# A change to a kernel

A Trainium2 kernel in Tile for eight cores. Each change is traced through the code before it is run; then its result is given, and at the end why.

## The inputs

From the reference program:

~~~python
D_MODEL = 2048
BATCH = 1
SEQ = 256
DEPTH = 2
ATTN_WIDTH = D_MODEL // 2
DIFF_HEAD_DIM = 64
DIFF_HEADS = ATTN_WIDTH // (2 * DIFF_HEAD_DIM)
S5_WIDTH = D_MODEL // 2
S5_GROUP = 16
S5_GROUPS = S5_WIDTH // S5_GROUP
S5_STATE = 64
IN_WIDTH = 3 * ATTN_WIDTH + S5_WIDTH
MIX_WIDTH = ATTN_WIDTH + S5_WIDTH
Q_BLOCK = 128
RWKV_HEAD = 64
RWKV_HEADS = D_MODEL // RWKV_HEAD
DECAY_LORA = 96
AAA_LORA = 96
GATE_LORA = 256
D_FF = -(-8 * D_MODEL // (3 * 256)) * 256
N_EVEN = (DEPTH + 1) // 2
N_ODD = DEPTH // 2
RMS_EPS = 1e-6
GN_EPS = 64e-5
F32 = jnp.float32
kernel_name = "hybrid_diffattn_s5_rwkv7_sandwich"
~~~

The reference program's inputs, by name, type and shape, before any split over the cores:

~~~text
x: bfloat16 [1, 256, 2048]
norm_gains: bfloat16 [2, 4, 2048]
ev_w_in: bfloat16 [1, 2048, 4096]
ev_lambda_qk: bfloat16 [1, 4, 64]
ev_attn_subln: bfloat16 [1, 128]
ev_s5_lambda_re: bfloat16 [1, 64, 64]
ev_s5_lambda_im: bfloat16 [1, 64, 64]
ev_s5_log_dt: bfloat16 [1, 64]
ev_s5_b_re: bfloat16 [1, 64, 64, 16]
ev_s5_b_im: bfloat16 [1, 64, 64, 16]
ev_s5_c_re: bfloat16 [1, 64, 16, 64]
ev_s5_c_im: bfloat16 [1, 64, 16, 64]
ev_s5_d: bfloat16 [1, 64, 16]
ev_s5_w_glu: bfloat16 [1, 1024, 1024]
ev_w_out: bfloat16 [1, 2048, 2048]
od_mu: bfloat16 [1, 6, 2048]
od_w_r: bfloat16 [1, 2048, 2048]
od_w_k: bfloat16 [1, 2048, 2048]
od_w_v: bfloat16 [1, 2048, 2048]
od_w0: bfloat16 [1, 2048]
od_w1: bfloat16 [1, 2048, 96]
od_w2: bfloat16 [1, 96, 2048]
od_a0: bfloat16 [1, 2048]
od_a1: bfloat16 [1, 2048, 96]
od_a2: bfloat16 [1, 96, 2048]
od_g1: bfloat16 [1, 2048, 256]
od_g2: bfloat16 [1, 256, 2048]
od_k_k: bfloat16 [1, 2048]
od_k_a: bfloat16 [1, 2048]
od_r_k: bfloat16 [1, 32, 64]
od_ln_w: bfloat16 [1, 2048]
od_ln_b: bfloat16 [1, 2048]
od_w_o: bfloat16 [1, 2048, 2048]
ffn_w_gate: bfloat16 [2, 2048, 5632]
ffn_w_up: bfloat16 [2, 2048, 5632]
ffn_w_down: bfloat16 [2, 5632, 2048]
~~~

## The kernel

This version passes the check below. Parts that the changes do not touch are left out, as marked.

~~~python
import math
import numpy as np
from concourse import mybir, bass
from concourse.kernels.custom_comms.mesh import tile_mesh_allgather_device, tile_mesh_alltoall_device
BF = mybir.dt.bfloat16
F32 = mybir.dt.float32
I32 = mybir.dt.int32
U8 = mybir.dt.uint8
ALU = mybir.AluOpType
AF = mybir.ActivationFunctionType
AX = mybir.AxisListType
G8 = [list(range(8))]
C8 = ("core_a", "core_b", "hbm")
NH = 1
TT = 32 // NH
D = 2048
NF = 16
DECAY = math.exp(-0.5)
CEN = DECAY * 64.0
MAGIC = 12582912.0
def input_shard_spec():
    return {
        "ev_s5_lambda_re": (None, C8, None),
        "ev_s5_lambda_im": (None, C8, None),
        "ev_s5_log_dt": (None, C8),
        "ev_s5_b_re": (None, C8, None, None),
        "ev_s5_b_im": (None, C8, None, None),
# ... lines 28 to 33 left out
        "od_w_v": (None, None, C8),
        "od_w0": (None, C8),
        "od_w2": (None, None, C8),
        "od_a0": (None, C8),
        "od_a2": (None, None, C8),
        "od_g2": (None, None, C8),
        "od_k_k": (None, C8),
        "od_k_a": (None, C8),
        "od_r_k": (None, C8, None),
        "od_ln_w": (None, C8),
        "od_ln_b": (None, C8),
        "od_w_o": (None, C8, None),
        "ffn_w_gate": (None, None, C8),
# ... lines 47 to 49 left out
def kernel(tc, ins, outs):
    nc = tc.nc
    V, S, P, T, SY = nc.vector, nc.scalar, nc.gpsimd, nc.tensor, nc.sync
    out = outs[0]
    pid_sp = SY.partition_id()
    pid_v = V.partition_id()
    wp_cm = tc.sbuf_pool(name="wp", bufs=1)
    wp = wp_cm.__enter__()
    ps_cm = tc.psum_pool(name="ps", bufs=8)
    ps = ps_cm.__enter__()
    cp_cm = tc.sbuf_pool(name="cp", bufs=1)
    cp = cp_cm.__enter__()
    mx_cm = tc.sbuf_pool(name="mx", bufs=1)
    mx = mx_cm.__enter__()
    def pst(shape, dt=F32):
        t = ps.tile([128, 512], F32, tag="ps", name="ps")
        v = t[:]
        if dt == BF:
            v = v.bitcast(BF)
        n = 1
        for s in shape[1:]:
            n *= s
        v = v[: shape[0], :n]
        if len(shape) == 3:
            v = v.rearrange("p (a b) -> p a b", a=shape[1])
        elif len(shape) == 4:
            v = v.rearrange("p (a b c) -> p a b c", a=shape[1], b=shape[2])
        return v
    def sb(shape, dt, name, pool=None, **kw):
        return (pool or wp).tile(shape, dt, name=name, **kw)
    def lastb(ap, n):
        return ap.unsqueeze(len(ap.shape)).to_broadcast([*ap.shape, n])
    def midb(ap, n, axis=1):
        shp = list(ap.shape)
        shp.insert(axis, n)
        return ap.unsqueeze(axis).to_broadcast(shp)
    x = ins["x"][0]
    xt = sb([128, 2, D], BF, "xt", mx, tag="xtc")
    for n in range(2):
        (SY if n == 0 else S).dma_start(out=xt[:, n, :], in_=x[128 * n:128 * (n + 1), :])
    gmat = sb([128, 128], BF, "gmat")
    SY.dma_start(out=gmat[:], in_=ins["norm_gains"].rearrange("l j (f p) -> (l j f) p", p=128))
    w_in = sb([128, NF, 4, 128], BF, "w_in", mx)
    wi = ins["ev_w_in"][0]
    for j in (3, 0, 1, 2):
        for q in range(4):
            SY.dma_start(
                out=w_in[:, 4 * q:4 * q + 4, j, :],
                in_=wi[512 * q:512 * (q + 1), bass.ds(pid_sp * 128 + 1024 * j, 128)].rearrange("(f p) c -> p f c", p=128),
            )
    vec = sb([24, 128], BF, "vec")
    for r0, ap in (
        (0, ins["ev_s5_lambda_re"].rearrange("o g p -> o (g p)")),
        (4, ins["ev_s5_lambda_im"].rearrange("o g p -> o (g p)")),
        (8, ins["ev_s5_d"].rearrange("o g p -> o (g p)")),
        (9, ins["ev_attn_subln"]),
        (10, ins["od_w0"]),
        (12, ins["od_a0"]),
        (14, ins["od_k_k"]),
        (16, ins["od_k_a"]),
        (18, ins["od_ln_w"]),
        (20, ins["od_ln_b"]),
        (22, ins["od_r_k"].rearrange("o g p -> o (g p)")),
    ):
        v = ap.rearrange("o (r q) -> (o r) q", q=128)
        S.dma_start(out=vec[r0:r0 + v.shape[0], :], in_=v)
    mumat = sb([96, 128], BF, "mumat")
    S.dma_start(out=mumat[:], in_=ins["od_mu"].rearrange("o j (f p) -> (o j f) p", p=128))
    ldt = sb([4, 2], BF, "ldt")
    S.dma_start(out=ldt[:], in_=ins["ev_s5_log_dt"].rearrange("o (i h) -> (o i) h", h=2))
    bsm = sb([128, 2, 4, 16], BF, "bsm")
    csm = sb([128, 2, 64], BF, "csm")
    for k, nm in enumerate(("re", "im")):
        S.dma_start(out=bsm[:, k], in_=ins["ev_s5_b_" + nm][0].rearrange("(i g) p h -> (g p) i h", g=2))
        S.dma_start(out=csm[:, k], in_=ins["ev_s5_c_" + nm][0].rearrange("g h p -> (g h) p"))
    lq = sb([128, 4, 64], BF, "lq")
    S.dma_start(out=lq[:], in_=ins["ev_lambda_qk"][0].partition_broadcast(128))
    slope_tab = nc.inline_tensor(
        np.repeat(np.exp2(-np.arange(1, 9, dtype=np.float32)), 128).reshape(8, 128).astype(np.float32), name="slope_tab")
    slope = sb([128, 1], F32, "slope")
    SY.dma_start(out=slope[:], in_=slope_tab[bass.ds(pid_sp, 1), :].rearrange("o (p u) -> (o p) u", u=1))
    w_glu = sb([128, 8, 128], BF, "w_glu", mx)
    SY.dma_start(out=w_glu[:], in_=ins["ev_s5_w_glu"][0].rearrange("(r p) c -> p r c", p=128))
    w_out = sb([128, 2, D], BF, "w_out", mx)
    for k in range(2):
        SY.dma_start(out=w_out[:, k, :], in_=ins["ev_w_out"][0][bass.ds(pid_sp * 128 + 1024 * k, 128), :])
    def load_ffn(l):
        gu, dn = [], []
        for q in range(4):
            t = sb([128, 4, 2, 704], BF, f"gu{q}", tag=f"gu{q}")
            for k, nm in enumerate(("ffn_w_gate", "ffn_w_up")):
                SY.dma_start(out=t[:, :, k, :], in_=ins[nm][l, 512 * q:512 * (q + 1), :].rearrange("(f p) c -> p f c", p=128))
            gu.append(t)
        for q in range(3):
            t = sb([128, 2, D], BF, f"dn{q}", tag=f"dn{q}")
            if q < 2:
                SY.dma_start(out=t[:], in_=ins["ffn_w_down"][l, 256 * q:256 * (q + 1), :].rearrange("(k p) c -> p k c", p=128))
            else:
                SY.dma_start(out=t[:, 0, :], in_=ins["ffn_w_down"][l, 512:640, :])
                SY.dma_start(out=t[:64, 1, :], in_=ins["ffn_w_down"][l, 640:704, :])
            dn.append(t)
        return gu, dn
    ffn0 = load_ffn(0)
    ident = sb([128, 128], BF, "ident")
    identf = sb([128, 128], F32, "identf")
    ones = sb([128, 128], BF, "ones")
    onesf = sb([128, 128], F32, "onesf")
    V.memset(identf[:], 1.0)
    P.affine_select(out=identf[:], in_=identf[:], pattern=[[-1, 128]], compare_op=ALU.is_equal, fill=0.0, base=0, channel_multiplier=1)
    V.tensor_copy(ident[:], identf[:])
    V.memset(ones[:], 1.0)
    V.memset(onesf[:], 1.0)
    bones = sb([128, 128], BF, "bones")
    V.memset(bones[:], 0.0)
    V.memset(bones[0:64, 0:64], 1.0)
    V.memset(bones[64:128, 64:128], 1.0)
    hpi = sb([128, 1], F32, "hpi")
    V.memset(hpi[:], math.pi / 2)
    eps = {}
    for k, v in (("rms", 1e-6), ("sub", 1e-5), ("gn", 64e-5)):
        eps[k] = sb([128, 1], F32, "eps_" + k)
        V.memset(eps[k][:], v)
    def rsqrt(o, i, scale, e):
        S.activation(o, i, AF.Sqrt, scale=scale, bias=eps[e][:])
        V.reciprocal(o, o)
    m256 = sb([128, 2, 128], BF, "m256")
    V.memset(m256[:], 1.0)
    P.affine_select(out=m256[:, 0, :], in_=m256[:, 0, :], pattern=[[1, 128]], compare_op=ALU.is_gt, fill=0.0, base=0, channel_multiplier=-1)
    P.affine_select(out=m256[:, 1, :], in_=m256[:, 1, :], pattern=[[1, 128]], compare_op=ALU.is_ge, fill=0.0, base=0, channel_multiplier=-1)
    lvT, lvN = [], []
    for b in (1, 2, 4, 8, 16, 32, 64):
        nb = 128 // (2 * b)
        mi = []
        for tr in range(2):
            mf = sb([128, 128], F32, "lvf", cp, tag="mg")
            V.memset(mf[:], 1.0)
            mv = mf[:].rearrange("p (g u c) -> p g u c", g=nb, u=2)
            keep = 1 - tr
            V.memset(mv[:, :, 1 - keep, :], 0.0)
            lo = 0 if keep == 1 else b
            m3 = mf[:].rearrange("p (g c) -> p g c", g=nb)
            P.affine_select(out=m3, in_=m3, pattern=[[-2 * b, nb], [0, 2 * b]], compare_op=ALU.is_ge, fill=0.0, base=-lo, channel_multiplier=1)
            P.affine_select(out=m3, in_=m3, pattern=[[2 * b, nb], [0, 2 * b]], compare_op=ALU.is_ge, fill=0.0, base=lo + b - 1, channel_multiplier=-1)
            mu8 = sb([128, 128], I32 if False else mybir.dt.uint16, f"lv{b}_{tr}")
            V.tensor_copy(mu8[:], mf[:])
            mi.append(mu8)
        lvT.append(mi[0])
        lvN.append(mi[1])
    gains = sb([128, 2, 4, NF], F32, "gains")
    p_ = pst([128, 128], BF)
    T.transpose(p_, gmat[:], ident[:])
    V.tensor_copy(gains[:].rearrange("p l j f -> p (l j f)"), p_)
    mu = sb([128, 6, NF], F32, "mu")
    p_ = pst([128, 96], BF)
    T.transpose(p_, mumat[:], ident[:96, :96])
    V.tensor_copy(mu[:].rearrange("p j f -> p (j f)"), p_)
    pv = sb([128, 24], F32, "pv")
    p_ = pst([128, 24], BF)
    T.transpose(p_, vec[:], ident[:24, :24])
    V.tensor_copy(pv[:], p_)
    ldtb = sb([4, 2, 64], BF, "ldtb")
    V.tensor_copy(ldtb[:], lastb(ldt[:], 64))
    dts = sb([128, 4], F32, "dts")
    p_ = pst([128, 4], BF)
    T.transpose(p_, ldtb[:].rearrange("a b c -> a (b c)"), ident[:4, :4])
    S.activation(dts[:], p_, AF.Exp)
    lprod = sb([128, 2, 64], F32, "lprod")
    lsum = sb([128, 2], F32, "lsum")
    lexp = sb([128, 2], F32, "lexp")
    nlam = sb([128, 1], F32, "nlam")
    lq4 = lq[:].rearrange("p (a b) d -> p a b d", b=2)
    V.tensor_mul(lprod[:], lq4[:, :, 0, :], lq4[:, :, 1, :])
    V.reduce_sum(lsum[:], lprod[:], axis=AX.X)
    S.activation(lexp[:], lsum[:], AF.Exp)
    V.tensor_sub(nlam[:], lexp[:, 1:2], lexp[:, 0:1])
    V.tensor_scalar_add(nlam[:], nlam[:], -0.2)
    subl = sb([128, 1], F32, "subl")
    V.tensor_scalar_mul(subl[:], pv[:, 9:10], 0.8)
    disti = sb([128, 2, 256], I32, "disti", mx, tag="pe")
    abias = sb([128, 2, 256], F32, "abias", mx)
    P.iota(disti[:], pattern=[[-128, 2], [1, 256]], base=0, channel_multiplier=-1)
    V.tensor_scalar(abias[:], disti[:], slope[:], None, op0=ALU.mult)
    P.affine_select(out=abias[:], in_=abias[:], pattern=[[128, 2], [-1, 256]], compare_op=ALU.is_ge, fill=-1e30, base=0, channel_multiplier=1)
    lr = sb([128, 4], F32, "lr")
    li = pv[:, 4:8]
    V.tensor_scalar_min(lr[:], pv[:, 0:4], -1e-4)
    mag = sb([128, 4], F32, "mag")
    tmp4 = sb([128, 4], F32, "tmp4")
    V.tensor_mul(tmp4[:], lr[:], dts[:])
    S.activation(mag[:], tmp4[:], AF.Exp)
    phr = sb([128, 4], F32, "phr")
    rnd4 = sb([128, 4], F32, "rnd4")
    V.tensor_mul(phr[:], li, dts[:])
    V.tensor_scalar_mul(phr[:], phr[:], 1.0 / (2 * math.pi))
    V.tensor_scalar(rnd4[:], phr[:], MAGIC, -MAGIC, op0=ALU.add, op1=ALU.add)
    V.tensor_sub(phr[:], phr[:], rnd4[:])
    tabs = sb([128, 2, 4, 256], BF, "tabs", mx)
    ioti = sb([128, 256], I32, "ioti", mx)
    iotf = sb([128, 256], F32, "iotf", mx)
    phs = sb([128, 4, 256], F32, "phs", mx, tag="phs")
    phr_r = sb([128, 4, 256], F32, "phr_r", mx, tag="phr")
    P.iota(ioti[:], pattern=[[1, 256]], base=0, channel_multiplier=0)
    V.tensor_copy(iotf[:], ioti[:])
    for i in range(4):
# ... lines 254 to 256 left out
    TWO_PI = 6.283185
    cs4 = sb([128, 2, 4], F32, "cs4")
    ab4 = sb([128, 4], F32, "ab4")
    S.activation(cs4[:, 1, :], phr[:], AF.Sin, scale=TWO_PI)
    S.activation(ab4[:], phr[:], AF.Abs)
    S.activation(cs4[:, 0, :], ab4[:], AF.Sin, scale=-TWO_PI, bias=hpi[:])
    S.activation(tabs[:, 1], phs[:], AF.Sin, scale=TWO_PI)
    S.activation(phr_r[:], phs[:], AF.Abs)
    S.activation(tabs[:, 0], phr_r[:], AF.Sin, scale=-TWO_PI, bias=hpi[:])
    abr = sb([128, 2, 4], F32, "abr")
    V.tensor_mul(abr[:], cs4[:], midb(mag[:], 2))
# ... lines 268 to 283 left out
    bt1 = sb([128, 4, 16], F32, "bt1")
    V.tensor_mul(bb[:, 0], bsm[:, 0], lastb(fre[:, 0], 16))
    V.tensor_mul(bt1[:], bsm[:, 1], lastb(fre[:, 1], 16))
    V.tensor_sub(bb[:, 0], bb[:, 0], bt1[:])
    V.tensor_mul(bb[:, 1], bsm[:, 1], lastb(fre[:, 0], 16))
    bt2 = sb([128, 4, 16], F32, "bt2")
    V.tensor_mul(bt2[:], bsm[:, 0], lastb(fre[:, 1], 16))
    V.tensor_add(bb[:, 1], bb[:, 1], bt2[:])
    BT = sb([128, 2, 4, 128], BF, "BT", mx)
    CT = sb([128, 3, 4, 128], BF, "CT", mx)
    for k in range(2):
        bd = sb([128, 4, 8, 16], BF, f"bd{k}", mx)
        V.memset(bd[:], 0.0)
        for i in range(4):
            for hh in range(2):
                V.tensor_copy(bd[64 * hh:64 * hh + 64, i, 2 * i + hh, :], bb[64 * hh:64 * hh + 64, k, i, :])
        p_ = pst([128, 4, 128], BF)
        for i in range(4):
            T.transpose(p_[:, i, :], bd[:, i].rearrange("p a b -> p (a b)"), ident[:])
        V.tensor_copy(BT[:, k], p_)
        cd = sb([128, 8, 64], BF, f"cd{k}", mx)
        V.tensor_copy(cd[:], midb(csm[:, k], 8))
        P.affine_select(out=cd[:], in_=cd[:], pattern=[[-16, 8], [0, 64]], compare_op=ALU.is_ge, fill=0.0, base=0, channel_multiplier=1)
        P.affine_select(out=cd[:], in_=cd[:], pattern=[[16, 8], [0, 64]], compare_op=ALU.is_ge, fill=0.0, base=15, channel_multiplier=-1)
        p_ = pst([128, 4, 128], BF)
        for i in range(4):
            T.transpose(p_[:, i, :], cd[:, 2 * i:2 * i + 2, :].rearrange("p a b -> p (a b)"), ident[:])
        if k == 0:
            V.tensor_copy(CT[:, 0], p_)
            V.tensor_scalar_mul(CT[:, 1], p_, -1.0)
        else:
            V.tensor_scalar_mul(CT[:, 2], p_, -1.0)
    ssq = sb([128, 2], F32, "ssq")
    junk = sb([128, D], BF, "junk", mx, tag="jnk")
    for n in range(2):
        S.activation(junk[:], xt[:, n, :], AF.Square, accum_out=ssq[:, n:n + 1])
    rstd_p = sb([128, 2], F32, "rstd_p")
    rsqrt(rstd_p[:], ssq[:], 1.0 / D, "rms")
    rbc = sb([128, 256], F32, "rbc", mx, tag="rbc")
    for n in range(2):
        dg = sb([128, 128], F32, f"dg{n}", mx)
        V.tensor_scalar(dg[:], identf[:], rstd_p[:, n:n + 1], None, op0=ALU.mult)
        p_ = pst([128, 128])
        T.matmul(p_, lhsT=onesf[:], rhs=dg[:], start=True, stop=True)
        V.tensor_copy(rbc[:, 128 * n:128 * n + 128], p_)
    xT = sb([128, NF, 256], BF, "xT", mx)
    for q in range(4):
        p_ = pst([128, 4, 256], BF)
        for k in range(4):
            f = 4 * q + k
            for n in range(2):
                T.transpose(p_[:, k, 128 * n:128 * n + 128], xt[:, n, 128 * f:128 * f + 128], ident[:])
        if q % 2:
            V.tensor_tensor(xT[:, 4 * q:4 * q + 4, :], p_, lastb(gains[:, 0, 0, 4 * q:4 * q + 4], 256), op=ALU.mult)
        else:
            for k in range(4):
                f = 4 * q + k
                S.activation(xT[:, f, :], p_[:, k, :], AF.Copy, scale=gains[:, 0, 0, f:f + 1])
    xo32 = sb([32, D], BF, "xo32", mx, tag="xo3")
    SY.dma_start(out=xo32[:], in_=x[bass.ds(pid_sp * 32, 32), :])
    xo = [sb([128, NF, TT], F32, f"xo{h}") for h in range(NH)]
    p_ = pst([128, NF, 32], BF)
    for f in range(NF):
        T.transpose(p_[:, f, :], xo32[:, 128 * f:128 * f + 128], ident[:32, :32])
    for h in range(NH):
        V.tensor_copy(xo[h][:], p_[:, :, TT * h:TT * h + TT])
    def proj(j):
        p = pst([128, 256])
        for f in range(NF):
            T.matmul(p, lhsT=w_in[:, f, j, :], rhs=xT[:, f, :], start=(f == 0), stop=(f == NF - 1))
        return p
    uT = sb([128, 256], BF, "uT", mx)
    qT = sb([128, 256], BF, "qT", mx)
    kT = sb([128, 256], BF, "kT", mx)
    va = sb([128, 2, 128], BF, "va", mx)
    V.tensor_mul(uT[:], proj(3), rbc[:])
    V.tensor_mul(qT[:], proj(0), rbc[:])
    V.tensor_mul(kT[:], proj(1), rbc[:])
    for n in range(2):
        p = pst([128, 128])
        for f in range(NF):
            T.matmul(p, lhsT=xT[:, f, 128 * n:128 * n + 128], rhs=w_in[:, f, 2, :], start=(f == 0), stop=(f == NF - 1))
        V.tensor_scalar(va[:, n, :], p, rstd_p[:, n:n + 1], None, op0=ALU.mult)
    zz = sb([128, 2, 4, 256], BF, "zz", mx, tag="phr")
    zin = sb([128, 2, 4, 256], BF, "zin", mx, tag="phs")
    xc = sb([128, 4, 4, 256], BF, "xc", mx, tag="xtc")
    py = pst([128, 256])
    for i in range(4):
        pb = pst([128, 2, 256])
        for k in range(2):
            T.matmul(pb[:, k, :], lhsT=BT[:, k, i, :], rhs=uT[:], start=True, stop=True)
        m = sb([128, 2, 2, 256], BF, "mrot", mx, bufs=2)
        V.tensor_tensor(m[:, 0], pb, midb(tabs[:, 0, i, :], 2), op=ALU.mult)
# ... lines 377 to 385 left out
    ysum = sb([128, 256], F32, "ysum", mx, tag="ysum")
    V.scalar_tensor_tensor(ysum[:], uT[:], pv[:, 8:9], py, op0=ALU.mult, op1=ALU.add)
    sc = sb([128, 2, 2, 256], F32, "sc", mx, tag="jnk")
    pe = sb([128, 2, 2, 256], BF, "pe", mx, tag="pe")
    mxv = sb([128, 2, 2], F32, "mxv", mx)
    sm = sb([128, 2, 2], F32, "sm", mx)
# ... lines 392 to 394 left out
    for t in range(2):
        kn = 128 * (t + 1)
        for j in range(2):
            p = pst([128, 256])
            T.matmul(p[:, :kn], lhsT=qT[64 * j:64 * j + 64, 128 * t:128 * t + 128], rhs=kT[64 * j:64 * j + 64, :kn], start=True, stop=True)
            V.scalar_tensor_tensor(sc[:, t, j, :kn], p[:, :kn], 0.125, abias[:, t, :kn], op0=ALU.mult, op1=ALU.add)
        V.tensor_reduce(mxv[:, t, :], sc[:, t, :, :kn], axis=AX.X, op=ALU.max, negate=True)
        for j in range(2):
            S.activation(pe[:, t, j, :kn], sc[:, t, j, :kn], AF.Exp, bias=mxv[:, t, j:j + 1], accum_out=sm[:, t, j:j + 1])
        V.reciprocal(rs[:, t, :], sm[:, t, :])
        V.tensor_mul(rs[:, t, 1:2], rs[:, t, 1:2], nlam[:])
        V.tensor_scalar(pe[:, t, 1, :kn], pe[:, t, 1, :kn], rs[:, t, 1:2], None, op0=ALU.mult)
        V.scalar_tensor_tensor(pc[:, t, :kn], pe[:, t, 0, :kn], rs[:, t, 0:1], pe[:, t, 1, :kn], op0=ALU.mult, op1=ALU.add)
    ppt = pst([128, 3, 128], BF)
    for n, (t, kb) in enumerate(((0, 0), (1, 0), (1, 1))):
        T.transpose(ppt[:, n, :], pc[:, t, 128 * kb:128 * kb + 128], ident[:])
    V.tensor_copy(pcT[:], ppt)
    pat = pst([128, 256])
    T.matmul(pat[:, 0:128], lhsT=va[:, 0, :], rhs=pcT[:, 0, :], start=True, stop=True)
    T.matmul(pat[:, 128:256], lhsT=va[:, 0, :], rhs=pcT[:, 1, :], start=True, stop=False)
    T.matmul(pat[:, 128:256], lhsT=va[:, 1, :], rhs=pcT[:, 2, :], start=False, stop=True)
    asq = sb([128, 256], BF, "asq", mx)
    S.activation(asq[:], pat, AF.Square)
    pss = pst([128, 256])
    T.matmul(pss, lhsT=ones[:], rhs=asq[:], start=True, stop=True)
    arp = sb([128, 256], F32, "arp", mx, tag="rbc")
    rsqrt(arp[:], pss, 1.0 / 128, "sub")
    mixT = sb([128, 2, 256], BF, "mixT", mx)
    V.scalar_tensor_tensor(mixT[:, 0, :], pat, subl[:], arp[:], op0=ALU.mult, op1=ALU.mult)
    yg = sb([128, 256], BF, "yg", mx)
    S.activation(yg[:], ysum[:], AF.Gelu_apprx_tanh)
    yall = sb([128, 8, 256], BF, "yall", mx, tag="xo3")
    tile_mesh_allgather_device(tc, yall[:], yg[:], "R p f -> S p R f", replica_groups=G8)
    pg = pst([128, 256])
    for r in range(8):
        T.matmul(pg, lhsT=w_glu[:, r, :], rhs=yall[:, r, :], start=(r == 0), stop=(r == 7))
    sg = sb([128, 256], F32, "sg", mx, tag="ysum")
    S.activation(sg[:], pg, AF.Tanh, scale=0.5)
    V.tensor_scalar(sg[:], sg[:], 0.5, 0.5, op0=ALU.mult, op1=ALU.add)
    V.tensor_mul(mixT[:, 1, :], sg[:], yg[:])
    def new_send():
        return [sb([128, 8, NF, TT], BF, f"snd{h}", cp, tag=f"snd{h}") for h in range(NH)]
    def mix_out(w, rhsT, snd):
        for f in range(NF):
            p = pst([128, 256])
            for k in range(2):
                T.matmul(p, lhsT=w[:, k, 128 * f:128 * f + 128], rhs=rhsT[:, k, :], start=(k == 0), stop=(k == 1))
            pv4 = p.rearrange("p (s h t) -> p s h t", s=8, h=NH)
            for h in range(NH):
                if (f + h) % 2:
                    V.tensor_copy(snd[h][:, :, f, :], pv4[:, :, h, :])
                else:
                    S.copy(snd[h][:, :, f, :], pv4[:, :, h, :])
    def rms(o, src, n, stag):
        sq = sb([128, NF, TT], BF, "sq", cp, bufs=NH)
        S.activation(sq[:], src, AF.Square)
        p = pst([128, TT])
        for f in range(NF):
            T.matmul(p, lhsT=ones[:], rhs=sq[:, f, :], start=(f == 0), stop=(f == NF - 1))
        rsqrt(o, p, 1.0 / D, "rms")
    def reduce_norm(snd_h, h, l, j, last=False):
        rcv = sb([128, 8, NF * TT], BF, f"rcv{h}", cp, tag=f"rcv{h}")
        tile_mesh_alltoall_device(tc, rcv[:], snd_h[:].rearrange("p s f t -> p s (f t)"), replica_groups=G8)
        pm = pst([128, NF, TT])
        pm2 = pm.rearrange("p f t -> p (f t)")
        for r in range(8):
            T.matmul(pm2, lhsT=ident[:], rhs=rcv[:, r, :], start=(r == 0), stop=(r == 7))
        mg = sb([128, NF, TT], F32, "mg", cp, bufs=NH)
        r1 = sb([128, TT], F32, "r1", cp, bufs=2)
        rms(r1[:], pm, 0, "a")
        V.tensor_tensor(mg[:], pm, lastb(gains[:, l, j, :], TT), op=ALU.mult)
        V.tensor_tensor(mg[:], mg[:], midb(r1[:], NF), op=ALU.mult)
        V.tensor_add(xo[h][:], xo[h][:], mg[:])
        if last:
            return None
        ln, jn = (l, 2) if j == 1 else (l + 1, 0)
        r2 = sb([128, TT], F32, "r2", cp, bufs=2)
        rms(r2[:], xo[h][:], 0, "b")
        xg = sb([128, NF, TT], F32, "xg", cp, bufs=NH)
        V.tensor_tensor(xg[:], xo[h][:], lastb(gains[:, ln, jn, :], TT), op=ALU.mult)
        ho = sb([128, NF, TT], BF, f"ho{h}", cp, tag=f"ho{h}")
        V.tensor_tensor(ho[:], xg[:], midb(r2[:], NF), op=ALU.mult)
        ha = sb([128, 8, NF, TT], BF, f"ha{h}", cp, tag=f"ha{h}")
        tile_mesh_allgather_device(
            tc, ha[:].rearrange("p r f t -> p r (f t)"), ho[:].rearrange("p f t -> p (f t)"), "R p f -> S p R f", replica_groups=G8)
        return ho, ha
    def ffn(w, ha, snd_h, h):
        gu, dn = w
        act = sb([128, 6, 8 * TT], BF, f"act{h}", cp, tag=f"act{h}")
        for m in range(6):
            mw = 128 if m < 5 else 64
            pp = []
            for k in range(2):
                p = pst([128, 8 * TT])
                for f in range(NF):
                    T.matmul(p[:mw], lhsT=gu[f // 4][:, f % 4, k, 128 * m:128 * m + mw], rhs=ha[:, :, f, :], start=(f == 0), stop=(f == NF - 1))
                pp.append(p)
            si = sb([128, 8 * TT], BF, "si", cp, bufs=2)
            S.activation(si[:mw], pp[0][:mw], AF.Silu)
            V.tensor_tensor(act[:mw, m, :], pp[1][:mw], si[:mw], op=ALU.mult)
        for f in range(NF):
            p = pst([128, 8 * TT])
            for m in range(6):
                mw = 128 if m < 5 else 64
                T.matmul(p, lhsT=dn[m // 2][:mw, m % 2, 128 * f:128 * f + 128], rhs=act[:mw, m, :], start=(m == 0), stop=(m == 5))
            pv3 = p.rearrange("p (s t) -> p s t", s=8)
            if f % 2:
                V.tensor_copy(snd_h[:, :, f, :], pv3)
            else:
                S.copy(snd_h[:, :, f, :], pv3)
    snd = new_send()
# ... lines 506 to 511 left out
    w_rkv = sb([128, NF, 3, 256], BF, "w_rkv", rkp)
    for j, nm in enumerate(("od_w_r", "od_w_k", "od_w_v")):
        SY.dma_start(out=w_rkv[:, :, j, :], in_=ins[nm][0].rearrange("(f p) c -> p f c", p=128))
    w_l1 = sb([128, NF, 448], BF, "w_l1", rkp)
    for c0, c1, nm in ((0, 96, "od_w1"), (96, 192, "od_a1"), (192, 448, "od_g1")):
        SY.dma_start(out=w_l1[:, :, c0:c1], in_=ins[nm][0].rearrange("(f p) c -> p f c", p=128))
    w_l2 = sb([128, 4, 256], BF, "w_l2", rkq)
    SY.dma_start(out=w_l2[:96, 0, :], in_=ins["od_w2"][0])
    SY.dma_start(out=w_l2[:96, 1, :], in_=ins["od_a2"][0])
    SY.dma_start(out=w_l2[:, 2:4, :], in_=ins["od_g2"][0].rearrange("(k p) c -> p k c", p=128))
    w_o = sb([128, 2, D], BF, "w_o", rkq)
    SY.dma_start(out=w_o[:], in_=ins["od_w_o"][0].rearrange("(k p) c -> p k c", p=128))
    hs = [reduce_norm(snd[h], h, 0, 1) for h in range(NH)]
    snd = new_send()
    for h in range(NH):
        ffn(ffn0, hs[h][1], snd[h], h)
    hs = [reduce_norm(snd[h], h, 0, 3) for h in range(NH)]
    ffn1 = load_ffn(1)
    w_mu = sb([128, NF, 3, 256], BF, "w_mu", rkp)
    for f in range(NF):
        for j, mj in enumerate((0, 2, 3)):
            V.tensor_scalar(w_mu[:, f, j, :], w_rkv[:, f, j, :], mu[:, mj, f:f + 1], None, op0=ALU.mult)
    xx = [sb([128, 8, NF, TT], BF, f"xx{h}", rkp) for h in range(NH)]
    for h in range(NH):
        ha = hs[h][1]
        V.tensor_sub(xx[h][:, :, :, 1:], ha[:, :, :, :TT - 1], ha[:, :, :, 1:])
        if h > 0:
            V.tensor_sub(xx[h][:, :, :, 0], hs[h - 1][1][:, :, :, TT - 1], ha[:, :, :, 0])
        else:
            V.tensor_sub(xx[h][:, 1:, :, 0], hs[NH - 1][1][:, :7, :, TT - 1], ha[:, 1:, :, 0])
            V.tensor_scalar_mul(xx[h][:, 0, :, 0], ha[:, 0, :, 0], -1.0)
    hid = sb([128, 4, 32], BF, "hid", rkp)
    V.memset(hid[:], 0.0)
    xm = sb([128, 3, NF, 32], BF, "xm", rkp)
    for h in range(NH):
        xxo = sb([128, NF, TT], BF, f"xxo{h}", rkp)
        V.tensor_copy(xxo[:], xx[h][:, bass.ds(pid_v, 1), :, :].rearrange("p o f t -> p (o f) t"))
        for n, mj in enumerate((1, 4, 5)):
            dst = xm[:, n, :, TT * h:TT * h + TT]
            V.tensor_tensor(dst, xxo[:], lastb(mu[:, mj, :], TT), op=ALU.mult)
            V.tensor_tensor(dst, dst, hs[h][0][:], op=ALU.add)
    for mt, (c0, cw, n) in enumerate(((0, 96, 0), (96, 96, 1), (192, 128, 2), (320, 128, 2))):
# ... lines 554 to 558 left out
        elif mt == 1:
            S.copy(hid[:cw, 1, :], p[:cw])
        else:
            st = sb([128, 32], F32, "st", rkp, bufs=2)
            S.activation(st[:], p, AF.Tanh, scale=0.5)
            V.tensor_scalar(hid[:, mt, :], st[:], 0.5, 0.5, op0=ALU.mult, op1=ALU.add)
    hall = sb([128, 8, 4, 32], BF, "hall", rkq)
    tile_mesh_allgather_device(tc, hall[:].rearrange("p r a t -> p r (a t)"), hid[:].rearrange("p a t -> p (a t)"), "R p f -> S p R f", replica_groups=G8)
    def rkv(j, ct):
        p = pst([128, 8, NH, TT])
        for h in range(NH):
            for f in range(NF):
                T.matmul(p[:, :, h, :], lhsT=w_rkv[:, f, j, 128 * ct:128 * ct + 128], rhs=hs[h][1][:, :, f, :], start=(f == 0), stop=False)
            for f in range(NF):
                T.matmul(p[:, :, h, :], lhsT=w_mu[:, f, j, 128 * ct:128 * ct + 128], rhs=xx[h][:, :, f, :], start=False, stop=(f == NF - 1))
        return p.rearrange("p r h t -> p (r h t)")
    rT = sb([128, 2, 256], BF, "rT", rkq)
    kTt = sb([128, 2, 256], BF, "kTt", rkq)
    vT = sb([128, 2, 256], BF, "vT", rkq)
    for j, dst in ((1, kTt), (0, rT), (2, vT)):
        for ct in range(2):
            p = rkv(j, ct)
            if ct:
                V.tensor_copy(dst[:, ct, :], p)
            else:
                S.copy(dst[:, ct, :], p)
    rkp_cm.__exit__(None, None, None)
# ... lines 586 to 589 left out
    omka = sb([128, 2], F32, "omka", rkq)
    V.tensor_scalar_mul(hw0[:], pv[:, 10:12], 0.5)
    V.tensor_scalar_mul(ha0[:], pv[:, 12:14], 0.5)
    V.tensor_scalar(omka[:], pv[:, 16:18], -1.0, 1.0, op0=ALU.mult, op1=ALU.add)
    lw = sb([128, 2, 256], F32, "lw", rk)
    aa = sb([128, 2, 256], F32, "aa", rk)
    gT = sb([128, 2, 256], BF, "gT", rk)
    for ct in range(2):
        cs = slice(128 * ct, 128 * ct + 128)
        p = pst([128, 256])
        T.matmul(p, lhsT=w_l2[:96, 0, cs], rhs=hall[:96, :, 0, :], start=True, stop=True)
        S.activation(lw[:, ct, :], p, AF.Tanh, scale=0.5, bias=hw0[:, ct:ct + 1])
        p = pst([128, 256])
        T.matmul(p, lhsT=w_l2[:96, 1, cs], rhs=hall[:96, :, 1, :], start=True, stop=True)
        S.activation(aa[:, ct, :], p, AF.Tanh, scale=0.5, bias=ha0[:, ct:ct + 1])
        p = pst([128, 256])
        for k in range(2):
# ... lines 607 to 610 left out
    L = sb([128, 2, 256], F32, "L", rk)
    for ct in range(2):
        for n in range(2):
            sl = slice(128 * n, 128 * n + 128)
            V.tensor_tensor_scan(L[:, ct, sl], onesf[:], lw[:, ct, sl], CEN, op0=ALU.mult, op1=ALU.add)
    Lp = sb([128, 2, 256], F32, "Lp", rk)
    V.tensor_sub(Lp[:], L[:], lw[:])
    Ep = sb([128, 2, 256], F32, "Ep", rk)
    Em = sb([128, 2, 256], F32, "Em", rk)
    Epp = sb([128, 2, 256], F32, "Epp", rk)
    S.activation(Em[:], L[:], AF.Exp, scale=-1.0)
    S.activation(Epp[:], Lp[:], AF.Exp)
    S.activation(Ep[:], L[:], AF.Exp)
# ... lines 624 to 633 left out
    T.matmul(p, lhsT=bones[:], rhs=ksq[:].rearrange("p a b -> p (a b)"), start=True, stop=True)
# ... lines 635 to 659 left out
    T.matmul(p, lhsT=bones[:], rhs=rkk[:].rearrange("p a b -> p (a b)"), start=True, stop=True)
# ... lines 661 to 689 left out
        T.matmul(p2, lhsT=arT[hp, ct, n, 0, :], rhs=bnT[hp, ct, tk], start=True, stop=True)
# ... lines 691 to 693 left out
    for lv in range(1, 7):
# ... lines 695 to 755 left out
    T.matmul(pm_, lhsT=bones[:], rhs=fl(yb), start=True, stop=True)
# ... lines 757 to 761 left out
    T.matmul(pv_, lhsT=bones[:], rhs=fl3(ysq), start=True, stop=True)
# ... lines 763 to 776 left out
    obuf = nc.dram_tensor("obuf", [8, 32, D], BF)
# ... lines 778 to 788 left out
        SY.dma_start(out=out[0].rearrange("(r t) c -> r t c", r=8)[:, TT * h:TT * h + TT, :], in_=obuf[:, TT * h:TT * h + TT, :])
# ... lines 790 to 792 left out
~~~

## The check

Each version is built for the chip and then run in the instruction-level simulator with its race detector on. The run must end, and the outputs must be finite and agree with the reference within bounds. A version can fail by a data race, a semaphore race, a deadlock, NaN or inf, wrong values, a read of memory that it has not written, or a refusal by the build. The simulator fills memory that was never written with NaN and refuses most reads of bytes that still belong to an earlier tile. Tile gives a tile its slot at its first write; tiles of one tag take their slots in the order in which the code first writes them, while other ready work may be reordered; a deadlock over slots is found when the kernel is built.

## Change 1, to the kernel above

~~~diff
--- before.py
+++ after.py
@@ -88,7 +88,7 @@
     for n in range(2):
         (SY if n == 0 else S).dma_start(out=xt[:, n, :], in_=x[128 * n:128 * (n + 1), :])
     gmat = sb([128, 128], BF, "gmat")
-    SY.dma_start(out=gmat[:], in_=ins["norm_gains"].rearrange("l j (f p) -> (l j f) p", p=128))
+    S.dma_start(out=gmat[:], in_=ins["norm_gains"].rearrange("l j (f p) -> (l j f) p", p=128))
     w_in = sb([128, NF, 4, 128], BF, "w_in", mx)
     wi = ins["ev_w_in"][0]
     for j in (3, 0, 1, 2):
@@ -97,37 +97,30 @@
                 out=w_in[:, 4 * q:4 * q + 4, j, :],
                 in_=wi[512 * q:512 * (q + 1), bass.ds(pid_sp * 128 + 1024 * j, 128)].rearrange("(f p) c -> p f c", p=128),
             )
-    vec = sb([24, 128], BF, "vec")
+    vec = sb([10, 128], BF, "vec")
     for r0, ap in (
         (0, ins["ev_s5_lambda_re"].rearrange("o g p -> o (g p)")),
         (4, ins["ev_s5_lambda_im"].rearrange("o g p -> o (g p)")),
         (8, ins["ev_s5_d"].rearrange("o g p -> o (g p)")),
         (9, ins["ev_attn_subln"]),
-        (10, ins["od_w0"]),
-        (12, ins["od_a0"]),
-        (14, ins["od_k_k"]),
-        (16, ins["od_k_a"]),
-        (18, ins["od_ln_w"]),
-        (20, ins["od_ln_b"]),
-        (22, ins["od_r_k"].rearrange("o g p -> o (g p)")),
     ):
         v = ap.rearrange("o (r q) -> (o r) q", q=128)
-        S.dma_start(out=vec[r0:r0 + v.shape[0], :], in_=v)
-    mumat = sb([96, 128], BF, "mumat")
-    S.dma_start(out=mumat[:], in_=ins["od_mu"].rearrange("o j (f p) -> (o j f) p", p=128))
+        P.dma_start(out=vec[r0:r0 + v.shape[0], :], in_=v)
     ldt = sb([4, 2], BF, "ldt")
-    S.dma_start(out=ldt[:], in_=ins["ev_s5_log_dt"].rearrange("o (i h) -> (o i) h", h=2))
+    P.dma_start(out=ldt[:], in_=ins["ev_s5_log_dt"].rearrange("o (i h) -> (o i) h", h=2))
     bsm = sb([128, 2, 4, 16], BF, "bsm")
     csm = sb([128, 2, 64], BF, "csm")
     for k, nm in enumerate(("re", "im")):
-        S.dma_start(out=bsm[:, k], in_=ins["ev_s5_b_" + nm][0].rearrange("(i g) p h -> (g p) i h", g=2))
-        S.dma_start(out=csm[:, k], in_=ins["ev_s5_c_" + nm][0].rearrange("g h p -> (g h) p"))
+        P.dma_start(out=bsm[:, k], in_=ins["ev_s5_b_" + nm][0].rearrange("(i g) p h -> (g p) i h", g=2))
+        P.dma_start(out=csm[:, k], in_=ins["ev_s5_c_" + nm][0].rearrange("g h p -> (g h) p"))
     lq = sb([128, 4, 64], BF, "lq")
-    S.dma_start(out=lq[:], in_=ins["ev_lambda_qk"][0].partition_broadcast(128))
+    P.dma_start(out=lq[:], in_=ins["ev_lambda_qk"][0].partition_broadcast(128))
     slope_tab = nc.inline_tensor(
         np.repeat(np.exp2(-np.arange(1, 9, dtype=np.float32)), 128).reshape(8, 128).astype(np.float32), name="slope_tab")
     slope = sb([128, 1], F32, "slope")
     SY.dma_start(out=slope[:], in_=slope_tab[bass.ds(pid_sp, 1), :].rearrange("o (p u) -> (o p) u", u=1))
+    xo32 = sb([32, D], BF, "xo32", mx, tag="xo3")
+    SY.dma_start(out=xo32[:], in_=x[bass.ds(pid_sp * 32, 32), :])
     w_glu = sb([128, 8, 128], BF, "w_glu", mx)
     SY.dma_start(out=w_glu[:], in_=ins["ev_s5_w_glu"][0].rearrange("(r p) c -> p r c", p=128))
     w_out = sb([128, 2, D], BF, "w_out", mx)
@@ -149,6 +142,20 @@
                 SY.dma_start(out=t[:64, 1, :], in_=ins["ffn_w_down"][l, 640:704, :])
             dn.append(t)
         return gu, dn
+    vecr = sb([14, 128], BF, "vecr")
+    for r0, ap in (
+        (0, ins["od_w0"]),
+        (2, ins["od_a0"]),
+        (4, ins["od_k_k"]),
+        (6, ins["od_k_a"]),
+        (8, ins["od_ln_w"]),
+        (10, ins["od_ln_b"]),
+        (12, ins["od_r_k"].rearrange("o g p -> o (g p)")),
+    ):
+        v = ap.rearrange("o (r q) -> (o r) q", q=128)
+        SY.dma_start(out=vecr[r0:r0 + v.shape[0], :], in_=v)
+    mumat = sb([96, 128], BF, "mumat")
+    SY.dma_start(out=mumat[:], in_=ins["od_mu"].rearrange("o j (f p) -> (o j f) p", p=128))
     ffn0 = load_ffn(0)
     ident = sb([128, 128], BF, "ident")
     identf = sb([128, 128], F32, "identf")
@@ -172,64 +179,46 @@
     def rsqrt(o, i, scale, e):
         S.activation(o, i, AF.Sqrt, scale=scale, bias=eps[e][:])
         V.reciprocal(o, o)
-    m256 = sb([128, 2, 128], BF, "m256")
-    V.memset(m256[:], 1.0)
-    P.affine_select(out=m256[:, 0, :], in_=m256[:, 0, :], pattern=[[1, 128]], compare_op=ALU.is_gt, fill=0.0, base=0, channel_multiplier=-1)
-    P.affine_select(out=m256[:, 1, :], in_=m256[:, 1, :], pattern=[[1, 128]], compare_op=ALU.is_ge, fill=0.0, base=0, channel_multiplier=-1)
-    lvT, lvN = [], []
-    for b in (1, 2, 4, 8, 16, 32, 64):
-        nb = 128 // (2 * b)
-        mi = []
-        for tr in range(2):
-            mf = sb([128, 128], F32, "lvf", cp, tag="mg")
-            V.memset(mf[:], 1.0)
-            mv = mf[:].rearrange("p (g u c) -> p g u c", g=nb, u=2)
-            keep = 1 - tr
-            V.memset(mv[:, :, 1 - keep, :], 0.0)
-            lo = 0 if keep == 1 else b
-            m3 = mf[:].rearrange("p (g c) -> p g c", g=nb)
-            P.affine_select(out=m3, in_=m3, pattern=[[-2 * b, nb], [0, 2 * b]], compare_op=ALU.is_ge, fill=0.0, base=-lo, channel_multiplier=1)
-            P.affine_select(out=m3, in_=m3, pattern=[[2 * b, nb], [0, 2 * b]], compare_op=ALU.is_ge, fill=0.0, base=lo + b - 1, channel_multiplier=-1)
-            mu8 = sb([128, 128], I32 if False else mybir.dt.uint16, f"lv{b}_{tr}")
-            V.tensor_copy(mu8[:], mf[:])
-            mi.append(mu8)
-        lvT.append(mi[0])
-        lvN.append(mi[1])
     gains = sb([128, 2, 4, NF], F32, "gains")
     p_ = pst([128, 128], BF)
     T.transpose(p_, gmat[:], ident[:])
     V.tensor_copy(gains[:].rearrange("p l j f -> p (l j f)"), p_)
-    mu = sb([128, 6, NF], F32, "mu")
-    p_ = pst([128, 96], BF)
-    T.transpose(p_, mumat[:], ident[:96, :96])
-    V.tensor_copy(mu[:].rearrange("p j f -> p (j f)"), p_)
+    ssq = sb([128, 2], F32, "ssq")
+    junk = sb([128, D], BF, "junk", mx, tag="jnk")
+    for n in range(2):
+        S.activation(junk[:], xt[:, n, :], AF.Square, accum_out=ssq[:, n:n + 1])
+    rstd_p = sb([128, 2], F32, "rstd_p")
+    rsqrt(rstd_p[:], ssq[:], 1.0 / D, "rms")
+    rbc = sb([128, 256], F32, "rbc", mx, tag="rbc")
+    for n in range(2):
+        dg = sb([128, 128], F32, f"dg{n}", mx)
+        V.tensor_scalar(dg[:], identf[:], rstd_p[:, n:n + 1], None, op0=ALU.mult)
+        p_ = pst([128, 128])
+        T.matmul(p_, lhsT=onesf[:], rhs=dg[:], start=True, stop=True)
+        V.tensor_copy(rbc[:, 128 * n:128 * n + 128], p_)
+    xT = sb([128, NF, 256], BF, "xT", mx)
+    for q in range(4):
+        p_ = pst([128, 4, 256], BF)
+        for k in range(4):
+            f = 4 * q + k
+            for n in range(2):
+                T.transpose(p_[:, k, 128 * n:128 * n + 128], xt[:, n, 128 * f:128 * f + 128], ident[:])
+        if q % 2:
+            V.tensor_tensor(xT[:, 4 * q:4 * q + 4, :], p_, lastb(gains[:, 0, 0, 4 * q:4 * q + 4], 256), op=ALU.mult)
+        else:
+            for k in range(4):
+                f = 4 * q + k
+                S.activation(xT[:, f, :], p_[:, k, :], AF.Copy, scale=gains[:, 0, 0, f:f + 1])
     pv = sb([128, 24], F32, "pv")
-    p_ = pst([128, 24], BF)
-    T.transpose(p_, vec[:], ident[:24, :24])
-    V.tensor_copy(pv[:], p_)
+    p_ = pst([128, 10], BF)
+    T.transpose(p_, vec[:], ident[:10, :10])
+    V.tensor_copy(pv[:, :10], p_)
     ldtb = sb([4, 2, 64], BF, "ldtb")
     V.tensor_copy(ldtb[:], lastb(ldt[:], 64))
     dts = sb([128, 4], F32, "dts")
     p_ = pst([128, 4], BF)
     T.transpose(p_, ldtb[:].rearrange("a b c -> a (b c)"), ident[:4, :4])
     S.activation(dts[:], p_, AF.Exp)
-    lprod = sb([128, 2, 64], F32, "lprod")
-    lsum = sb([128, 2], F32, "lsum")
-    lexp = sb([128, 2], F32, "lexp")
-    nlam = sb([128, 1], F32, "nlam")
-    lq4 = lq[:].rearrange("p (a b) d -> p a b d", b=2)
-    V.tensor_mul(lprod[:], lq4[:, :, 0, :], lq4[:, :, 1, :])
-    V.reduce_sum(lsum[:], lprod[:], axis=AX.X)
-    S.activation(lexp[:], lsum[:], AF.Exp)
-    V.tensor_sub(nlam[:], lexp[:, 1:2], lexp[:, 0:1])
-    V.tensor_scalar_add(nlam[:], nlam[:], -0.2)
-    subl = sb([128, 1], F32, "subl")
-    V.tensor_scalar_mul(subl[:], pv[:, 9:10], 0.8)
-    disti = sb([128, 2, 256], I32, "disti", mx, tag="pe")
-    abias = sb([128, 2, 256], F32, "abias", mx)
-    P.iota(disti[:], pattern=[[-128, 2], [1, 256]], base=0, channel_multiplier=-1)
-    V.tensor_scalar(abias[:], disti[:], slope[:], None, op0=ALU.mult)
-    P.affine_select(out=abias[:], in_=abias[:], pattern=[[128, 2], [-1, 256]], compare_op=ALU.is_ge, fill=-1e30, base=0, channel_multiplier=1)
     lr = sb([128, 4], F32, "lr")
     li = pv[:, 4:8]
     V.tensor_scalar_min(lr[:], pv[:, 0:4], -1e-4)
@@ -313,40 +302,23 @@
             V.tensor_scalar_mul(CT[:, 1], p_, -1.0)
         else:
             V.tensor_scalar_mul(CT[:, 2], p_, -1.0)
-    ssq = sb([128, 2], F32, "ssq")
-    junk = sb([128, D], BF, "junk", mx, tag="jnk")
-    for n in range(2):
-        S.activation(junk[:], xt[:, n, :], AF.Square, accum_out=ssq[:, n:n + 1])
-    rstd_p = sb([128, 2], F32, "rstd_p")
-    rsqrt(rstd_p[:], ssq[:], 1.0 / D, "rms")
-    rbc = sb([128, 256], F32, "rbc", mx, tag="rbc")
-    for n in range(2):
-        dg = sb([128, 128], F32, f"dg{n}", mx)
-        V.tensor_scalar(dg[:], identf[:], rstd_p[:, n:n + 1], None, op0=ALU.mult)
-        p_ = pst([128, 128])
-        T.matmul(p_, lhsT=onesf[:], rhs=dg[:], start=True, stop=True)
-        V.tensor_copy(rbc[:, 128 * n:128 * n + 128], p_)
-    xT = sb([128, NF, 256], BF, "xT", mx)
-    for q in range(4):
-        p_ = pst([128, 4, 256], BF)
-        for k in range(4):
-            f = 4 * q + k
-            for n in range(2):
-                T.transpose(p_[:, k, 128 * n:128 * n + 128], xt[:, n, 128 * f:128 * f + 128], ident[:])
-        if q % 2:
-            V.tensor_tensor(xT[:, 4 * q:4 * q + 4, :], p_, lastb(gains[:, 0, 0, 4 * q:4 * q + 4], 256), op=ALU.mult)
-        else:
-            for k in range(4):
-                f = 4 * q + k
-                S.activation(xT[:, f, :], p_[:, k, :], AF.Copy, scale=gains[:, 0, 0, f:f + 1])
-    xo32 = sb([32, D], BF, "xo32", mx, tag="xo3")
-    SY.dma_start(out=xo32[:], in_=x[bass.ds(pid_sp * 32, 32), :])
-    xo = [sb([128, NF, TT], F32, f"xo{h}") for h in range(NH)]
-    p_ = pst([128, NF, 32], BF)
-    for f in range(NF):
-        T.transpose(p_[:, f, :], xo32[:, 128 * f:128 * f + 128], ident[:32, :32])
-    for h in range(NH):
-        V.tensor_copy(xo[h][:], p_[:, :, TT * h:TT * h + TT])
+    lprod = sb([128, 2, 64], F32, "lprod")
+    lsum = sb([128, 2], F32, "lsum")
+    lexp = sb([128, 2], F32, "lexp")
+    nlam = sb([128, 1], F32, "nlam")
+    lq4 = lq[:].rearrange("p (a b) d -> p a b d", b=2)
+    V.tensor_mul(lprod[:], lq4[:, :, 0, :], lq4[:, :, 1, :])
+    V.reduce_sum(lsum[:], lprod[:], axis=AX.X)
+    S.activation(lexp[:], lsum[:], AF.Exp)
+    V.tensor_sub(nlam[:], lexp[:, 1:2], lexp[:, 0:1])
+    V.tensor_scalar_add(nlam[:], nlam[:], -0.2)
+    subl = sb([128, 1], F32, "subl")
+    V.tensor_scalar_mul(subl[:], pv[:, 9:10], 0.8)
+    disti = sb([128, 2, 256], I32, "disti", mx, tag="pe")
+    abias = sb([128, 2, 256], F32, "abias", mx)
+    P.iota(disti[:], pattern=[[-128, 2], [1, 256]], base=0, channel_multiplier=-1)
+    V.tensor_scalar(abias[:], disti[:], slope[:], None, op0=ALU.mult)
+    P.affine_select(out=abias[:], in_=abias[:], pattern=[[128, 2], [-1, 256]], compare_op=ALU.is_ge, fill=-1e30, base=0, channel_multiplier=1)
     def proj(j):
         p = pst([128, 256])
         for f in range(NF):
@@ -423,7 +395,7 @@
     V.scalar_tensor_tensor(mixT[:, 0, :], pat, subl[:], arp[:], op0=ALU.mult, op1=ALU.mult)
     yg = sb([128, 256], BF, "yg", mx)
     S.activation(yg[:], ysum[:], AF.Gelu_apprx_tanh)
-    yall = sb([128, 8, 256], BF, "yall", mx, tag="xo3")
+    yall = sb([128, 8, 256], BF, "yall", mx, tag="xT")
     tile_mesh_allgather_device(tc, yall[:], yg[:], "R p f -> S p R f", replica_groups=G8)
     pg = pst([128, 256])
     for r in range(8):
@@ -432,6 +404,12 @@
     S.activation(sg[:], pg, AF.Tanh, scale=0.5)
     V.tensor_scalar(sg[:], sg[:], 0.5, 0.5, op0=ALU.mult, op1=ALU.add)
     V.tensor_mul(mixT[:, 1, :], sg[:], yg[:])
+    xo = [sb([128, NF, TT], F32, f"xo{h}") for h in range(NH)]
+    p_ = pst([128, NF, 32], BF)
+    for f in range(NF):
+        T.transpose(p_[:, f, :], xo32[:, 128 * f:128 * f + 128], ident[:32, :32])
+    for h in range(NH):
+        V.tensor_copy(xo[h][:], p_[:, :, TT * h:TT * h + TT])
     def new_send():
         return [sb([128, 8, NF, TT], BF, f"snd{h}", cp, tag=f"snd{h}") for h in range(NH)]
     def mix_out(w, rhsT, snd):
@@ -527,6 +505,36 @@
         ffn(ffn0, hs[h][1], snd[h], h)
     hs = [reduce_norm(snd[h], h, 0, 3) for h in range(NH)]
     ffn1 = load_ffn(1)
+    mu = sb([128, 6, NF], F32, "mu")
+    p_ = pst([128, 96], BF)
+    T.transpose(p_, mumat[:], ident[:96, :96])
+    V.tensor_copy(mu[:].rearrange("p j f -> p (j f)"), p_)
+    p_ = pst([128, 14], BF)
+    T.transpose(p_, vecr[:], ident[:14, :14])
+    V.tensor_copy(pv[:, 10:24], p_)
+    m256 = sb([128, 2, 128], BF, "m256")
+    V.memset(m256[:], 1.0)
+    P.affine_select(out=m256[:, 0, :], in_=m256[:, 0, :], pattern=[[1, 128]], compare_op=ALU.is_gt, fill=0.0, base=0, channel_multiplier=-1)
+    P.affine_select(out=m256[:, 1, :], in_=m256[:, 1, :], pattern=[[1, 128]], compare_op=ALU.is_ge, fill=0.0, base=0, channel_multiplier=-1)
+    lvT, lvN = [], []
+    for b in (1, 2, 4, 8, 16, 32, 64):
+        nb = 128 // (2 * b)
+        mi = []
+        for tr in range(2):
+            mf = sb([128, 128], F32, "lvf", cp, tag="mg")
+            V.memset(mf[:], 1.0)
+            mv = mf[:].rearrange("p (g u c) -> p g u c", g=nb, u=2)
+            keep = 1 - tr
+            V.memset(mv[:, :, 1 - keep, :], 0.0)
+            lo = 0 if keep == 1 else b
+            m3 = mf[:].rearrange("p (g c) -> p g c", g=nb)
+            P.affine_select(out=m3, in_=m3, pattern=[[-2 * b, nb], [0, 2 * b]], compare_op=ALU.is_ge, fill=0.0, base=-lo, channel_multiplier=1)
+            P.affine_select(out=m3, in_=m3, pattern=[[2 * b, nb], [0, 2 * b]], compare_op=ALU.is_ge, fill=0.0, base=lo + b - 1, channel_multiplier=-1)
+            mu8 = sb([128, 128], I32 if False else mybir.dt.uint16, f"lv{b}_{tr}")
+            V.tensor_copy(mu8[:], mf[:])
+            mi.append(mu8)
+        lvT.append(mi[0])
+        lvN.append(mi[1])
     w_mu = sb([128, NF, 3, 256], BF, "w_mu", rkp)
     for f in range(NF):
         for j, mj in enumerate((0, 2, 3)):
~~~

### Trace

1. The hunks, in the diff's order.
 a. `gmat` load moves from SY to S.
 b. `vec` shrinks to [10,128]; its loads and those of `ldt`, `bsm`, `csm`, `lq` go to P; the `od_*` rows and `mumat` leave; `xo32` (tag `xo3`) is loaded earlier on SY.
 c. New `vecr` [14,128] and `mumat` are loaded on SY before `load_ffn(0)`.
 d. `m256`, `lvT`/`lvN`, `mu` leave setup; `ssq`, `junk`, `rstd_p`, `rbc`, `dg`, `xT` move up; `pv` gets only columns 0..9; the `lprod`..`abias` block leaves.
 e. That block reappears before `proj`; the old `xo` build leaves.
 f. `yall` takes tag `xT` in place of `xo3`.
 g. `xo` is built after `mixT[:, 1, :]`.
 h. After `ffn1 = load_ffn(1)`: `mu`, `pv[:, 10:24]`, `m256` and masks (`lvf`, pool `cp`, tag `mg`).

2. Loads on P: is a GpSimd DMA legal for these operands? All destinations are SBUF and the sources DRAM, with no transpose. The Trainium skill's DMA page restricts only transposes to the SP and ACT queues. The same transfers ran on S, where a cast is not possible, so the dtypes agree. The largest descriptor count is `bsm[:, k]`: 128 partitions × 4 runs = 512. For `lq` the source repeats through `partition_broadcast(128)`, and a source may repeat. These P instructions write fresh tiles, so no earlier access to those tiles holds them ahead of `P.affine_select` on `identf`. Closed.

3. Row mapping of `vec`/`vecr`. `vec`: lambda_re 0..3, lambda_im 4..7, d row 8, subln row 9; ten rows filled. `vecr`: w0 0..1, a0 2..3, k_k 4..5, k_a 6..7, ln_w 8..9, ln_b 10..11, r_k 12..13. Each has 256 local values, hence two rows of 128, and all fourteen are filled. `V.tensor_copy(pv[:, 10:24], p_)` puts w0 at 10, a0 at 12, k_k at 14, k_a at 16, ln_w at 18, ln_b at 20, r_k at 22: the old columns exactly.

4. The transposes. `T.transpose(p_, vec[:], ident[:10, :10])` has a 10-row input and a 10×10 identity, output [128,10] bf16. The PSUM page says 2-byte transposes write two slots at a time, so an odd count would spill; 10, 14 and 96 are all even and start on a word. The copies read exactly those columns. Closed.

5. Is any `pv` column read before its write? Early readers are `pv[:, 0:4]`, `li = pv[:, 4:8]`, `pv[:, 8:9]` and `pv[:, 9:10]`, all inside the first copy. The printed readers of columns 10 and above are `hw0` (`pv[:, 10:12]`), `ha0` (12:14) and `omka` (16:18), after the `rkv` calls and hence after the second copy. Lines 586 to 589, 624 to 633 and 635 to 659 are left out, but they too come after it. `pv` is one `wp` tile, not re-created, so columns 0..9 stay.

6. The moved-up block: are its inputs defined? `rsqrt` and `eps` stand above `gains`; `identf`, `onesf`, `ident` are filled in the setup that stays; `xt` is loaded first; `gains` is copied before `xT` scales by `gains[:, 0, 0, ...]`. First trip q=0: S scales four slices of `p_` [128,4,256] bf16 (2048 bytes, one bank); last, q=3: V multiplies the four at once. Nothing in it uses `pv` or `dts`.

7. Shared tags inside `mx` after the reordering. `jnk`: `junk` then `sc`. `rbc`: `rbc` then `arp`. `xtc`: `xt` then `xc`, and `xt`'s readers are the squares and the xT transposes, all before `xc`. `phs`/`phr`: `phs`, `phr_r` then `zin`, `zz`; the diff does not touch them. `pe`: `disti` then `pe`, with `disti` last read by `V.tensor_scalar(abias[:], disti[:], ...)`, now before `proj`, still ahead of the attention loop. No cycle of slots is formed.

8. The late block's consumers. `nlam`, `subl` and `abias` are first read in the attention loop and in `mixT[:, 0, :]`, below hunk e. `slope` and `lq` are loaded by then, and the semaphores follow the tile reads. The left-out lines 254-256 and 268-283 sit in the S5 setup between; whether they name any of these is not shown, and none of these names has a printed S5 use.

9. `yall` on tag `xT`: can it overwrite `xT`, or wait for something that waits for it? If the untagged `xT` takes its name as tag, the slot is 16×256×2 = 8192 bytes and `yall` needs 8×256×2 = 4096, so it fits. `xT`'s last readers are `proj(3)`, `proj(0)`, `proj(1)` and the two `va` matmul groups, all before `yg`. The release of `xT` thus depends on nothing from `yall`. If the tags differ, `yall` simply gets 4096 bytes of its own in `mx`; no complete total can be formed. The peers' writes into `yall` must wait for this core's slot, as they had to wait for `xo32`'s transposes before; that goes through the collective's dependency on the tile. No cycle found.

10. `xo32` now lives across `yall`. With `yall` gone from `xo3`, its slot has one occupant, loaded early and read by sixteen transposes in hunk g. `xo` is then written before `reduce_norm` adds to `xo[h][:]`; `new_send` and `mix_out` do not touch it. The `mx` close is in or after the left-out lines 506-511, below hunk g, so the read of `xo32` precedes it.

11. PSUM rotation. Each moved `pst` tile is written by T and evacuated by V or S with no dependence on a later tile. Long holders include `py` and `pat`; no moved `pst` falls within `py`'s span, and the `xo` tile follows the last read of `pat`. Hunk h adds two short tiles between feed-forward and `w_mu`. Eight slots suffice.

12. Masks on tag `mg`. Two `reduce_norm` calls write `mg` [128,16,32] fp32 (2048 bytes) first, then fourteen `lvf` tiles of 512 bytes. The last `mg` is released by `V.tensor_add(xo[h][:], ...)`, inside the second call. For b=1, tr=0: memset, zero half, two selects on P, copy to `lv1_0`; then the next `lvf` reuses the slot. b=8 and b=64 with tr=1 repeat the chain. Each `lv{b}_{tr}` is its own `wp` tile. `mu` is copied before `w_mu` reads `mu[:, mj, f:f + 1]`; the masks' level loop is later still.

13. Space: `vecr` adds 256 bytes per partition; the rest is moved. The growth is small apart from the tag case in step 9.

14. Weighing: no certain fault. The riskiest new access is `yall` in `xT`'s slot, closed by the `va` group `T.matmul(p, lhsT=xT[:, f, 128 * n:128 * n + 128], ...)` being the last read and standing ahead of `yg`; next is the split `pv`, closed by the copy into `pv[:, 10:24]` before `hw0`. The forecast is a pass.

Verdict before the run: it passes the check (chance of passing: 88 in 100).

### Result

The version passed the check.

## Why change 1 passed

A near version deadlocked:

~~~text
concourse.bass_interp.DeadlockException: Deadlock detected!
Tile yall_634 (needed by I-637, InstRemoteDMABroadcastHostgenTriggerAnt from custom_comms/mesh.py::135) is waiting for a slot of tag 'xo3' of pool 'mx' (bufs=1); all of that tag's slots are held by xo32_149.
Tile gu0_1262 (needed by I-1263, InstDMACopy from kernel.py::134) is waiting for a slot of tag 'gu0' (without tag= or offset=, a tile's tag is its name) of pool 'wp' (bufs=1); all of that tag's slots are held by gu0_166.
[cut]
~~~

From that version to this one:

~~~diff
--- before.py
+++ after.py
@@ -396,5 +396,5 @@
     yg = sb([128, 256], BF, "yg", mx)
     S.activation(yg[:], ysum[:], AF.Gelu_apprx_tanh)
-    yall = sb([128, 8, 256], BF, "yall", mx, tag="xo3")
+    yall = sb([128, 8, 256], BF, "yall", mx, tag="xT")
     tile_mesh_allgather_device(tc, yall[:], yg[:], "R p f -> S p R f", replica_groups=G8)
     pg = pst([128, 256])
~~~

The easiest place to break is the slot for `yall`. The change moves the `xo` transposes, the readers of `xo32[:, 128 * f:128 * f + 128]`, below the allgather. With `tag="xo3"` and one slot, `yall` could be written only after `xo32` was released, and so only after transposes that the code writes later.

The near version's message names this pair: `yall_634` waits for a slot of tag 'xo3' of pool 'mx' (bufs=1), held by `xo32_149`. What closes the circle is likely tag `ps`. The check above states that tiles of one tag are first written in code order, and `pg`, whose matmuls read `yall`, precedes the `p_` of the `xo` transposes. So `p_` waits behind `pg`, `pg` waits for `yall`, and `yall` waits for `xo32`. The `gu0_1262` line is likely a consequence: the load of feed-forward 1's weights waits for the slot that feed-forward 0's weights still hold.

`yall = sb([128, 8, 256], BF, "yall", mx, tag="xT")` breaks the circle. The message states that an untagged tile's tag is its name, so `yall` shares the slot of `xT`. The last readers of `xT` are `proj` and the `va` matmuls, above `yg`, and none needs `yall`.

In the kernel before the change, `tag="xo3"` was safe because the `xo` transposes stood above the allgather.

The trace in hindsight. The forecast was right, and step 9 decided it: the release of `xT` depends on nothing from `yall`; step 10 adds that `xo32` now has tag `xo3` to itself. Recounted: `xT` takes 8192 bytes, `yall` 4096, `mg` 2048, and fourteen `lvf` tiles take 512 each. The trace did not spell out that `ps` order ties the moved transposes behind `pg`. Step 9 left open whether an untagged tile's tag is its name; the near version's message settles that it is. Step 10's place for the close of `mx`, part of step 5 and part of step 8 rested on left-out lines; the pass shows no fault there in the simulator. A run on the chip: not run.

To carry over. When a change moves a tile's last reader below the first write of another tile of the same one-slot tag, check whether that reader can still run without the second tile, the code order of first writes on other shared tags such as PSUM included.
